# A change to a kernel

A Trainium2 kernel in raw Bass. Each change is traced through the code before it is run; then its result is given, and at the end why.

## The inputs

From the reference program:

~~~python
D_MODEL = 1024
BATCH = 1
SEQ = 256
DEPTH = 2
N_HEADS = 8
N_KV_HEADS = 2
HEAD_DIM = 64
GQA_GROUP = N_HEADS // N_KV_HEADS
ATTN_WIDTH = N_HEADS * HEAD_DIM
KV_WIDTH = N_KV_HEADS * HEAD_DIM
WINDOW = 128
BLOCK = 128
ROPE_THETA = 500000.0
ROT_DIM = HEAD_DIM // 4
POOL_SIZES = (2, 4, 8, 16)
POOL_WIDTH = D_MODEL // 2
POOL_GROUP = POOL_WIDTH // len(POOL_SIZES)
N_BRANCHES = 2
IN_WIDTH = ATTN_WIDTH + 2 * KV_WIDTH + POOL_WIDTH + N_BRANCHES * D_MODEL
D_FF = 2816
EPS = 1e-6
SSD_D_INNER = D_MODEL
SSD_HEADDIM = 64
SSD_HEADS = SSD_D_INNER // SSD_HEADDIM
SSD_GROUPS = 2
SSD_HPG = SSD_HEADS // SSD_GROUPS
SSD_STATE = 128
SSD_CONV = 4
SSD_CHUNK = 128
SSD_CONV_DIM = SSD_D_INNER + 2 * SSD_GROUPS * SSD_STATE
RET_HEADS = 4
RET_QK_DIM = 128
RET_HEAD_V = D_MODEL // RET_HEADS
RET_CHUNK = 128
ROPE_BASE = 10000.0
ATT_Q_HEADS = 16
ATT_KV_HEADS = 2
ATT_GROUP = ATT_Q_HEADS // ATT_KV_HEADS
ATT_HEAD_DIM = D_MODEL // ATT_Q_HEADS
ATT_BLOCK = 128
REL_BUCKETS = 32
def setup_inputs(seed=0):
    out = dict(first_inputs(seed))
    for name, value in second_inputs(seed + 1).items():
        if name != "x":
            out[name + "_2"] = value
    return out
def setup_inputs(seed=0):
    import zlib
    import numpy as np
    out = dict(_drawn_inputs(seed))
    spreads = {}
    factors = {'b_gate': 5.766, 'attn_sink': 8.0, 'attn_sinks_2': 6.973}
    for name, (base, spread) in spreads.items():
        noise = np.random.default_rng([zlib.crc32(name.encode()), seed]).standard_normal(out[name].shape)
        drawn = base * np.exp(spread * noise) if base else spread * noise
        out[name] = __import__('jax').numpy.asarray(drawn.astype(out[name].dtype))
    for name, factor in factors.items():
        out[name] = (out[name] * factor).astype(out[name].dtype)
    return out
~~~

## The kernel

This version passes the check below. Parts that the changes do not touch are left out, as marked.

~~~python
from contextlib import ExitStack
import numpy as np
import concourse.bass as bass
from concourse import mybir
ALU = mybir.AluOpType
ACT = mybir.ActivationFunctionType
AX = mybir.AxisListType
F32 = mybir.dt.float32
F32R = mybir.dt.float32r
ds = bass.ds
P = 128
EPS = 1e-6
# ... lines 13 to 23 left out
                if isinstance(places, int):
                    places = [(k + i) % n for i in range(places)]
                for i, place in enumerate(places):
                    self.total[place] += 1
                    self.at[name, i] = (place, self.total[place])
                k = places[-1] + 1
    def use(self, name, i=0):
        return self.at[name, i]
MIXER_UNITS = (21, 56)
# ... lines 33 to 39 stand in the diff
SPLITS = (
    [("mixp", 2), ("turn_y", 4)],
    [("turn_r", 4), ("turn_s", 4), ("turn_y", 4)],
)
CHUNKS = (
    [("q", (0,)), ("kv", (1,)), ("p", (0,)), ("gate", (1, 0, 1)), ("pv0", (0,)), ("gate_b", (1,)), ("br_p", (1, 1)),
     ("br_a", (0, 1))],
    [("rqk", (0, 1)), ("akv", (0,)), ("aq", (1, 0)), ("rv", (1, 0)), ("rg", (1, 0)), ("gate_r", (1, 0)), ("pv0", (1,)),
     ("br_r", (0, 1)), ("gate_a0", (0,)), ("pv1", (1,)), ("gate_a1", (0,)), ("xbc", (1, 0, 1)), ("br_a", (0, 1)),
# ... lines 49 to 67 left out
    last = {}
# ... lines 69 to 73 left out
        last=last,
        work=Table(4, every(WORK)),
# ... lines 76 to 81 left out
def build(nc, a):
    depth, dm, d_ff = a["ffn1_w1"].shape
    kd = dm // P
    half = dm // 2
# ... lines 86 to 102 left out
    with ExitStack() as ctx:
        def sb(name, shape, dt=F32):
            return ctx.enter_context(nc.sbuf_tensor(name, shape, dt))
        def sem(name):
            return ctx.enter_context(nc.semaphore(name))
# ... lines 108 to 115 left out
        after = nc.alloc_sbuf_tensor_at("after", [P, 16, 2, P], F32, offset=nc.sbuf_base - 2 * kd * 2 * P * 4)
        ident = sb("ident", [P, P])
        field = sb("field", [P, 14400])
# ... lines 119 to 142 left out
        decay = blk[:, 0:1024].rearrange("p (h q) -> p h q", h=4)
        rope2 = blk[:, 1024:1536].rearrange("p (r s n) -> p r s n", r=2, s=2)
        rel_bias = blk[:, 1536:5632].rearrange("p (h k) -> p h k", h=16)
        work = [ctx.enter_context(nc.psum_tensor(f"work{i}", [P, 512], F32)) for i in range(4)]
# ... lines 147 to 153 left out
        A = dict(
            gate=[view(0, 2, dm), view(2048, 2, dm)],
            qk=view(4096, 2, 640), v=view(5888, 2, P),
            p=view(6144, 2, 512),
            qT=view(7168, 8, 2 * P), e=lambda g, r, hp: view(9216 + 512 * (4 * r + hp), 2, 2 * P), pooled=view(13312, 4, 2 * P),
# ... lines 159 to 162 left out
        R = dict(qk=view(2048, 2, dm), v=view(4096, 2, dm), g=view(6144, 2, dm), qT=view(8192, 8, 2 * P),
# ... lines 164 to 172 left out
        B = dict(q=view(11776, 2, dm), oT=view(11776, 4, 2 * P), k=view(13824, 2, P), v=view(14080, 2, P),
                 kk=view(2048, 2, 2, P), kT=view(3072, 2, 2 * P), qT=view(8192, 8, 2 * P), gate=view(9728, 2, dm), e=places)
# ... lines 175 to 197 left out
        work_filled = [sem(f"work_filled{i}") for i in range(4)]
# ... lines 199 to 212 left out
        chunk_read = [sem(f"chunk_read{i}") for i in range(2)]
        exponents_bounded = sem("exponents_bounded")
        dve_step = sem("dve_step")
        rows_ready = sem("rows_ready")
# ... lines 217 to 222 left out
        probs_turned_low = sem("probs_turned_low")
        pv_done = sem("pv_done")
        out_hi = sem("out_hi")
        out_split = sem("out_split")
        gate_ready = sem("gate_ready")
        mixed_ready = sem("mixed_ready")
        table_ready = sem("table_ready")
        scratch_stored = sem("scratch_stored")
# ... lines 231 to 236 stand in the diff
        padded_ready = sem("padded_ready")
        conv_ready = sem("conv_ready")
        xc_ready = sem("xc_ready")
        sums_ready = sem("sums_ready")
        sums_stored = sem("sums_stored")
        sums_loaded = [sem(f"sums_loaded{i}") for i in range(4)]
        after_ready = sem("after_ready")
        decay_ready = sem("decay_ready")
# ... lines 245 to 269 left out
        def count(kind, block, l, name, i=0):
            return T[kind].use((block, l, name), i)
# ... lines 272 to 304 left out
        def chunk_count(block, l, name, i=0, r=1):
            pair, n = count("chunks", block, l, name, i)
            return pair, n * 2 + (r + 1)
        def hidden_slot(step):
            return 0 if step % 2 else 2
        def events(block, l, per, k):
            return l * per[block] + (per[0] * depth if block else 0) + k
        PASSES, ROWS, GATES = (1, 2), (0, 2), (8, 12)
        def key_tiles(block, r):
            return 2 if not block or r else 1
        def gain(name):
            return {"f1": 0, "m": 8, "f2": 16, "s": 24, "ret": 32}[name]
        block_ = ctx.enter_context(nc.Block())
        @block_.sync
        def _(sp):
            def load(pos, parts):
# ... lines 321 to 324 left out
                for dst, src in parts(raw[:, at, :]):
                    sp.dma_start(dst, src).then_inc(raw_loaded[at], 16)
# ... lines 327 to 329 left out
            def gate_up(block, name, l, j, k0):
                wg, wu, off, _ = w_f[block, name]
                def parts(dst):
                    d = dst.rearrange("p (t s n) -> p t s n", t=4, s=2)
# ... lines 334 to 336 left out
            def down(block, name, l, j):
                wd = a[w_f[block, name][3]].rearrange("l (t p) n -> l t p n", p=P)
                def parts(dst):
                    d = dst.rearrange("p (t n) -> p t n", t=2)
                    return tuple((d[:, t, :], wd[l, j * 2 + t, :, :]) for t in range(2))
                return parts
            def small(block, l, name):
# ... lines 344 to 348 left out
                if block:
                    src = {"f1": "ffn1_post_g_2", "f2": "ffn2_post_g_2", "m": "mix_post_g_2"}[name]
                    sp.dma_start(post[:, :], a[src][ds(l, 1), :].partition_broadcast(P)).then_inc(post_loaded, 16)
# ... lines 352 to 357 left out
            def mixer_small(block, l):
                if not block:
                    for dst, src in ((band, "band"), (window, "window")):
                        sp.dma_start(dst, a[src]).then_inc(blk_loaded, 16)
# ... lines 362 to 367 left out
            def ffn(block, name, l, between=lambda j: None):
# ... lines 369 to 371 left out
                else:
                    for t in (0, 2):
                        for dst, src in gate_up(block, name, l, 0, 0)(raw[:, 0, :]):
                            sp.dma_start(dst[:, t:t + 2, :], src[:, t:t + 2, :]) \
# ... lines 376 to 387 left out
            def whole(name, l, k0, c0, cols=512, kts=4):
                def parts(dst):
                    d = dst[:, 0:kts * cols].rearrange("p (t n) -> p t n", t=kts)
# ... lines 391 to 408 left out
            def mixer2(l):
# ... lines 410 to 415 left out
                def branch(i, between=lambda: None):
                    w = a["w_branch_2"].rearrange("l m (t p) n -> l m p t n", p=P)
                    for c in range(2):
                        for k in (0, 4):
                            def parts(dst, c=c, k=k):
                                d = dst.rearrange("p (t n) -> p t n", t=4)
# ... lines 422 to 441 left out
                def again():
                    pair, n = chunk_count(1, l, "gate_r", 1)
                    sp.wait_ge(chunk_read[pair], n)
# ... lines 445 to 463 left out
            def second_block(j):
                if j == 1:
                    for dst, src in ((decay, a["decay"]), (rope2, a["rope2"])):
                        sp.dma_start(dst, src).then_inc(blk_loaded, 16)
# ... lines 468 to 479 left out
            for r in range(2):
                for c in range(2):
                    sp.wait_ge(h_ready, h_count(len(stages), r, c))
                    sp.dma_start(a["out"][0, r * P:(r + 1) * P, c * half:(c + 1) * half],
                                 h[:, r, c * half:(c + 1) * half]).then_inc(stored, 16)
            sp.wait_ge(stored, 64)
        @block_.gpsimd
        def _(pool):
# ... lines 488 to 490 left out
            def power(dst, src, n):
                nc.gpsimd.tensor_tensor(dst, src, minus_half[:, 0:1], ALU.pow).then_inc(rs_ready, 1)
# ... lines 493 to 540 left out
        def _(pe):
# ... lines 542 to 555 left out
            def turn(block, l, name, src, pairs, wait):
                for i in pairs:
# ... lines 558 to 560 left out
                    transposes(bank, src, 2 * i * P).then_inc(work_filled[bank], 1)
            def turned(block, l, name, i):
                bank, n = count("work", block, l, name, i)
                pe.wait_ge(work_read[bank], n + 1)
# ... lines 565 to 670 left out
            def part(block, l, name, i, q, pos, r, x, kts=4, cols=512, units=2, turn_name=None):
                pair, n = count("chunks", block, l, name, i)
                if q == 0:
                    pe.wait_ge(chunk_read[pair], n * 2 - 1 + r)
                slot, nu = unit_count(pos)
                pe.wait_ge(unit_split[slot], nu + 1)
                for t in range(kts):
                    kt = kts * q + t
                    if turn_name and r == 0 and kt % 2 == 0:
                        turned(block, l, turn_name, kt // 2)
# ... lines 681 to 687 left out
            def project_out(block, l, pos):
                def rows(c, q, r, turn_name=None):
# ... lines 690 to 692 left out
                    if q == 0:
                        pair, n = T["last"][block, l][r]
                        pe.wait_ge(chunk_read[pair], n + c + 1)
                    for t in range(4):
                        kt = 4 * q + t
                        if turn_name and kt % 2 == 0:
                            turned(block, l, turn_name, kt // 2)
# ... lines 700 to 711 left out
            def fill(block, l, name, i=0):
                bank, n = count("work", block, l, name, i)
                pe.wait_ge(work_read[bank], n)
                return work[bank], work_filled[bank]
# ... lines 716 to 729 left out
            def probs_turned(block, l, g, r, e):
                nk = key_tiles(block, r)
                for hp in range(4):
                    bank, filled = fill(block, l, f"probsT{g}{r}", hp)
                    pe.wait_ge(probs_scaled, events(block, l, [8 * n for n in PASSES], 8 * g + 4 * r + hp + 1))
# ... lines 735 to 739 left out
            def values(block, l, g, r, e, v, kv):
                nk = key_tiles(block, r)
                pair, n = count("chunks", block, l, f"pv{g}")
                pe.wait_ge(chunk_read[pair], n * 2)
                if not block and not r:
                    pe.wait_ge(probs_turned_low, l + 1)
                for i in range(0, 4, 2):
                    for s in range(2):
                        if block or r:
                            turned(block, l, f"probsT{g}{r}", i + s)
# ... lines 750 to 758 left out
            def turn_mixed(block, l, c):
                turn(block, l, "turn_y", mixed2 if block else A["gate"][0], (2 * c, 2 * c + 1), lambda i: pe.wait_ge(
                    mixed_ready, events(block, l, (4, 4), 2 * c + 2)))
            def mixer1(l):
# ... lines 763 to 769 left out
                def both(name, i, q):
                    for r in range(2):
                        rows(name, i, q, r)
# ... lines 773 to 775 left out
                both("gate", 0, 0)
                pe.wait_ge(blk_loaded, events(0, l, (48, 48), 48))
                pair, n = chunk_count(0, l, "p")
                pe.wait_ge(chunk_read[pair], n)
# ... lines 780 to 789 left out
                for i in range(2):
                    bank, filled = fill(0, l, "mixp", i)
                    turned(0, l, "pool", i)
# ... lines 793 to 797 left out
                both("gate", 1, 0)
                pe.wait_ge(qk_turned, l + 1)
                scores(0, l, 0, 0, lambda hp: A["qT"][:, hp, :], lambda hp: A["qT"][:, 4 + hp // 2, :])
                both("gate", 1, 1)
                scores(0, l, 0, 1, lambda hp: A["qT"][:, hp, :], lambda hp: A["qT"][:, 4 + hp // 2, :])
                both("gate", 2, 0)
                both("gate", 2, 1)
                both("gate_b", 0, 0)
                both("gate_b", 0, 1)
                probs_turned(0, l, 0, 1, A["e"])
                turned(0, l, "mixp", 0)
                turned(0, l, "mixp", 1)
                both("br_p", 0, 0)
# ... lines 811 to 814 left out
                pair, n = chunk_count(0, l, "pv0")
                pe.wait_ge(chunk_read[pair], n)
                both("br_a", 0, 0)
# ... lines 818 to 821 left out
            def mixer2(l):
# ... lines 823 to 826 left out
                def transposed(name, src, tiles, k0=0):
                    for i in range(tiles // 2):
                        bank, n = count("work", 1, l, name, k0 + i)
                        pe.wait_ge(work_read[bank], n)
                        transposes(bank, src, 2 * i * P).then_inc(work_filled[bank], 1)
                def half(name, c, q, first, r, x=xt, turn_name=None):
                    part(1, l, name, c, q, m + first + q, r, x, turn_name=turn_name)
                def both(name, c, q, first, x=xt, turn_name=None):
                    for r in range(2):
                        half(name, c, q, first, r, x, turn_name)
                pair, _ = count("chunks", 1, l, "rqk")
                first_chunk(number[1, l, "m"], m, lambda r: acc[2 * pair + r][:, :])
                chunk("rqk", 1, 2)
# ... lines 840 to 867 stand in the diff
                    probs_turned(1, l, g, r, B["e"])
                def gather(g, r):
                    values(1, l, g, r, B["e"], B["v"], lambda hp: g)
                attend(0, 0)
                chunk("rg", 0, 14)
                for c in range(2):
                    pair, n = chunk_count(1, l, "rv", c)
                    pe.wait_ge(chunk_read[pair], n)
                for i in range(4):
                    r, hp = divmod(i, 2)
                    bank, filled = fill(1, l, "ret", i)
                    for s in range(2):
                        hd = 2 * hp + s
                        turned(1, l, "decay", hd)
                        v = slice(hd * 256, hd * 256 + 256)
                        last = nc.tensor.matmul(bank[:, s * 256:(s + 1) * 256], R["w"][:, hd, r * P:(r + 1) * P],
                                                R["v"][:, 0, v], start=True, stop=not r)
                        if r:
                            last = nc.tensor.matmul(bank[:, s * 256:(s + 1) * 256], R["w"][:, hd, 2 * P:3 * P],
                                                    R["v"][:, 1, v], start=False, stop=True)
# ... lines 888 to 890 left out
                both("gate_r", 0, 0, 18)
                attend(0, 1)
                both("gate_r", 0, 1, 18)
                both("gate_r", 1, 0, 20)
                gather(0, 0)
                turn(1, l, "turn_r", R["g"], range(4), lambda i: pe.wait_ge(ret_ready, l + 1))
                both("gate_r", 1, 1, 20)
                turn_probs(0, 1)
                both("br_r", 0, 0, 22, yt, "turn_r")
                gather(0, 1)
                attend(1, 0)
                both("br_r", 0, 1, 22, yt, "turn_r")
                both("br_r", 1, 0, 24, yt)
                attend(1, 1)
                both("br_r", 1, 1, 24, yt)
                both("gate_a0", 0, 0, 26)
                turn_probs(1, 0)
                both("gate_a0", 0, 1, 26)
                gather(1, 0)
                turn_probs(1, 1)
                both("gate_a1", 0, 0, 28)
                gather(1, 1)
                both("gate_a1", 0, 1, 28)
# ... lines 914 to 923 left out
                def turn_xbc(pairs):
                    for i in pairs:
                        bank, n = count("work", 1, l, "xbcT", i)
                        pe.wait_ge(work_read[bank], n)
                        transposes(bank, S["rows"], 2 * i * P).then_inc(work_filled[bank], 1)
                pe.wait_ge(out_split, l + 1)
                both("br_a", 0, 0, 36, yt)
                pair, n = chunk_count(1, l, "xbc", 2)
                pe.wait_ge(chunk_read[pair], n)
                turn_xbc(range(4))
                pair, n = chunk_count(1, l, "pv1")
                pe.wait_ge(chunk_read[pair], n)
                both("br_a", 0, 1, 36, yt)
# ... lines 937 to 948 left out
                both("z", 1, 0, 42)
                turn_xs(1)
                both("z", 1, 1, 42)
# ... lines 952 to 964 left out
                def weigh(hd):
                    pair, n = count("chunks", 1, l, "ys", hd // 8)
                    if hd % 8 == 0:
                        pe.wait_ge(chunk_read[pair], n * 2)
# ... lines 969 to 977 left out
                half("gate_s", 0, 0, 44, 0)
                half("gate_s", 0, 0, 44, 1)
                carried()
                heads(range(0, 3))
                half("gate_s", 0, 1, 44, 0)
                heads(range(3, 6))
                half("gate_s", 0, 1, 44, 1)
                heads(range(6, 8))
                half("gate_s", 1, 0, 46, 0)
                heads(range(8, 11))
                half("gate_s", 1, 0, 46, 1)
                heads(range(11, 16))
                half("gate_s", 1, 1, 46, 0)
                turn(1, l, "turn_s", S["y"], range(4), lambda i: pe.wait_ge(y_ready, 2 * l + (1 + i // 2)))
                half("gate_s", 1, 1, 46, 1)
                chunk("br_s", 0, 48, yt, "turn_s")
                both("br_s", 1, 0, 50, yt)
                turn_mixed(1, l, 0)
                both("br_s", 1, 1, 50, yt)
# ... lines 997 to 1003 left out
        def _(act):
# ... lines 1005 to 1020 left out
            def turn_hi(block, l, name, pairs, dst, k0, scale):
                for i in pairs:
                    bank, n = count("work", block, l, name, i)
                    act.wait_ge(work_filled[bank], n)
                    for t in range(2):
                        s = vec[:, scale[2 * i + t]:scale[2 * i + t] + 1] if isinstance(scale, list) else scale
                        last = nc.scalar.activation(dst[:, k0 + 2 * i + t, :], work[bank][:, t * 256:(t + 1) * 256],
                                                    ACT.Copy, scale=s)
                    last.then_inc(hi_turned, 1)
            def squares(src, k, to):
                for r in range(2):
                    last = nc.scalar.activation(to[:, r * dm:(r + 1) * dm], src[:, r, :], ACT.Square,
# ... lines 1033 to 1037 left out
            def square_out(stage, pos, r):
                slot, n = used_count(pos, r)
                summed, m = half_count(stage, r)
                for c in range(2):
# ... lines 1042 to 1046 left out
                    nc.scalar.activation(junk[:, i * half:(i + 1) * half], acc[i][:, :], ACT.Square,
                                         scale=dm ** -0.5, accum_out=sq[:, i:i + 1]).then_inc(out_squared, 1)
            def square_added(r):
                for c in range(2):
                    act.wait_ge(h_added, 2 * r + c + 1)
                    i = 2 * r + c
                    last = nc.scalar.activation(junk[:, i * half:(i + 1) * half], h[:, r, c * half:(c + 1) * half],
# ... lines 1054 to 1165 left out
            def take(block, l, name, i, pos, parts, func=ACT.Copy):
                pair, _ = count("chunks", block, l, name, i)
                for r in range(2):
                    slot, n = used_count(pos, r)
                    act.wait_ge(unit_used[slot], n)
                    for cols, dst in parts:
                        last = nc.scalar.activation(dst(r), acc[2 * pair + r][:, cols], func, scale=rs[:, r:r + 1])
                    last.then_inc(chunk_read[pair], 1)
            def copy_bank(block, l, name, i, dst):
                bank, n = count("work", block, l, name, i)
                act.wait_ge(work_filled[bank], n)
                nc.scalar.copy(dst, work[bank][:, :].rearrange("p (t n) -> p t n", t=2)).then_inc(work_read[bank], 1)
            def gate(block, l, name, i, g, k):
                pair, _ = count("chunks", block, l, name, i)
                for r in range(2):
                    act.wait_ge(chunk_read[pair], chunk_count(block, l, name, i, r)[1])
                    nc.scalar.activation(g[:, r, :], g[:, r, :], ACT.Tanh, scale=0.5).then_inc(gate_ready, 1)
            def softmax(block, l, g, r, e):
                cols = P * key_tiles(block, r)
                act.wait_ge(tops_ready, events(block, l, [2 * n for n in PASSES], 2 * g + r + 1))
# ... lines 1186 to 1192 left out
            def scale_probs(block, l, g, r, e):
                act.wait_ge(inv_ready, events(block, l, [2 * n for n in PASSES], 2 * g + r + 1))
# ... lines 1195 to 1199 left out
            def values_high(block, l, g):
                pair, _ = count("chunks", block, l, f"pv{g}")
                for c in range(2):
                    act.wait_ge(pv_done, events(block, l, [4 * n for n in PASSES], 4 * g + 2 + c + 1))
                    nc.scalar.copy(yt_hi[:, 4 + 2 * c:6 + 2 * c, :], acc[2 * pair + c][:, :].rearrange("p (t n) -> p t n", t=2)) \
                        .then_inc(out_hi, 1)
            def copy_probs(block, l, g, r, e):
                n = 2 * P * key_tiles(block, r)
                for hp in range(4):
                    bank, m = count("work", block, l, f"probsT{g}{r}", hp)
                    act.wait_ge(work_filled[bank], m)
                    nc.scalar.copy(e(g, r, hp).rearrange("p s n -> p (s n)"), work[bank][:, 0:n]).then_inc(work_read[bank], 1)
            def mixer1(l):
                m = first_unit[0, l, "m"]
                at = [m + 4]
                def through(u):
                    while at[0] <= m + u:
                        split(at[0])
                        at[0] += 1
                act.wait_ge(scratch_stored, 16 * PIECES)
                act.wait_ge(rs_ready, norm_count(0, l, "pre_m", 1))
                take(0, l, "q", 0, m + 1, [(slice(0, 512), lambda r: A["qk"][:, r, 0:512])])
                through(5)
                take(0, l, "kv", 0, m + 2, [(slice(0, P), lambda r: A["qk"][:, r, 512:640]),
# ... lines 1224 to 1227 left out
                for i in range(2):
                    copy_bank(0, l, "pool", i, A["pooled"][:, 2 * i:2 * i + 2, :])
# ... lines 1230 to 1253 left out
            def mixer2(l):
# ... lines 1255 to 1260 left out
                def through(u):
                    ahead(m + u + 1 - at[0])
                def rows(name, c, last, dst, func=ACT.Copy):
                    take(1, l, name, c, m + last, [(slice(0, 512), lambda r: dst[:, r, c * 512:(c + 1) * 512])], func)
                ahead(1)
                act.wait_ge(rs_ready, norm_count(1, l, "pre_m", 1))
                rows("rqk", 0, 1, R["qk"])
                through(5)
                rows("rqk", 1, 3, R["qk"])
                through(6)
                take(1, l, "akv", 0, m + 5, [(slice(0, P), lambda r: B["k"][:, r, :]),
                                             (slice(P, 2 * P), lambda r: B["v"][:, r, :]),
                                             (slice(2 * P, KV), lambda r: dt_x[:, r, :])])
                through(8)
# ... lines 1275 to 1288 stand in the diff
                softmax(1, l, 0, 0, B["e"])
                act.wait_ge(dt_abs_ready, l + 1)
                nc.scalar.activation(dt_e[:, :, :], dt_abs[:, :, :], ACT.Exp, scale=-1.0)
                nc.scalar.activation(a_exp, row[:, 16:32], ACT.Exp).then_inc(dt_exp_ready, 1)
                through(17)
                scale_probs(1, l, 0, 0, B["e"])
                rows("rg", 0, 15, R["g"], ACT.Silu)
                through(19)
                rows("rg", 1, 17, R["g"], ACT.Silu)
                copy_probs(1, l, 0, 0, B["e"])
                through(21)
                softmax(1, l, 0, 1, B["e"])
                through(22)
                gate(1, l, "gate_r", 0, mixed2[:, :, 0:512], 0)
                scale_probs(1, l, 0, 1, B["e"])
                turn_hi(1, l, "turn_r", range(4), yt_hi, 0, [gain("ret") + t for t in range(kd)])
                through(23)
                copy_probs(1, l, 0, 1, B["e"])
# ... lines 1307 to 1309 left out
                for c in range(2):
                    act.wait_ge(pv_done, events(1, l, [4 * n for n in PASSES], 2 + c + 1))
                    nc.scalar.copy(B["oT"][:, 2 * c:2 * c + 2, :], acc[2 * pair + c][:, :].rearrange("p (t n) -> p t n", t=2)) \
                        .then_inc(chunk_read[pair], 1)
                through(25)
                softmax(1, l, 1, 0, B["e"])
                through(27)
                scale_probs(1, l, 1, 0, B["e"])
                softmax(1, l, 1, 1, B["e"])
                through(28)
                scale_probs(1, l, 1, 1, B["e"])
                through(29)
                copy_probs(1, l, 1, 0, B["e"])
                slot, n = used_count(m + 25)
                act.wait_ge(unit_used[slot], n)
                pair, n = chunk_count(1, l, "pv0")
                act.wait_ge(chunk_read[pair], n)
                nc.scalar.copy(yt_hi[:, 0:4, :], B["oT"]).then_inc(out_hi, 1)
                through(30)
                copy_probs(1, l, 1, 1, B["e"])
                gate(1, l, "gate_a0", 0, B["gate"][:, :, 0:512], 4)
                values_high(1, l, 1)
                through(32)
                gate(1, l, "gate_a1", 0, B["gate"][:, :, 512:1024], 6)
# ... lines 1334 to 1340 left out
                def take_xbc(i):
                    bank, n = count("work", 1, l, "xbcT", i)
                    act.wait_ge(work_filled[bank], n)
# ... lines 1344 to 1424 left out
        def _(dve):
# ... lines 1426 to 1430 left out
            for i in range(2):
                dve.sem_inc(chunk_read[i], 2)
# ... lines 1433 to 1475 left out
            def add(stage, pos, r, by, signal):
                for c in range(2):
                    summed(stage, pos, r, c)
                    hh = h[:, r, c * half:(c + 1) * half]
# ... lines 1480 to 1556 left out
            def ffn(block, name, l):
# ... lines 1558 to 1566 left out
                def turn_blocks(step):
                    dve.wait_ge(hidden_ready, silus_before + 2 * step + 2)
                    for i in range(4):
                        for o in range(4):
                            src = hid[32 * i:32 * i + 32, :, :].rearrange("p r (t n) -> p t r n", t=2)
                            dst = hid_t[32 * o:32 * o + 32, :, :].rearrange("p t (r n) -> p t r n", r=2)
# ... lines 1573 to 1618 left out
            def add_bias(block, l, name, i, pos, g, slot_, c, rows=range(2)):
                pair, _ = count("chunks", block, l, name, i)
                for r in rows:
                    slot, n = used_count(pos, r)
                    dve.wait_ge(unit_used[slot], n)
                    nc.vector.scalar_tensor_tensor(g[:, r, :], acc[2 * pair + r][:, :], rs[:, r:r + 1],
                                                   bias[:, slot_, c * half:(c + 1) * half], ALU.mult, ALU.add) \
                        .then_inc(chunk_read[pair], 1)
            def place_k(kk, k):
                for r in range(2):
                    last = nc.vector.tensor_copy(kk[:, r, :, :].rearrange("p g (s d) -> p g s d", s=2),
                                                 k(r).rearrange("p (g d) -> p g d", g=2).unsqueeze(2).broadcast_to([P, 2, 2, 64]))
                return last
            def mask_scores(block, l, g, r, e, by_head, sink):
                cols = P * key_tiles(block, r)
                for hp in range(4):
                    bank, n = count("work", block, l, f"scores{g}{r}", hp)
                    dve.wait_ge(work_filled[bank], n)
# ... lines 1637 to 1648 left out
            def values_low(block, l, g):
                pair, _ = count("chunks", block, l, f"pv{g}")
                for c in range(2):
                    dve.wait_ge(out_hi, events(block, l, (2, 3), (block + c + 1)))
                    nc.vector.tensor_tensor(yt_lo[:, 4 + 2 * c:6 + 2 * c, :],
                                            acc[2 * pair + c][:, :].rearrange("p (t n) -> p t n", t=2),
                                            yt_hi[:, 4 + 2 * c:6 + 2 * c, :].bitcast(F32), ALU.subtract) \
                        .then_inc(chunk_read[pair], 1)
            def gated(block, l, name, c, pos, g, k, rows=range(2)):
                pair, _ = count("chunks", block, l, name, c)
                dve.wait_ge(gate_ready, events(block, l, GATES, k))
                for r in rows:
                    slot, n = used_count(pos, r)
                    dve.wait_ge(unit_used[slot], n)
                    gg = g[:, r, c * half:(c + 1) * half]
                    nc.vector.scalar_tensor_tensor(gg, gg, 1.0, acc[2 * pair + r][:, :], ALU.add, ALU.mult) \
                        .then_inc(chunk_read[pair], 1)
            def mixer1(l):
# ... lines 1667 to 1670 left out
                def through(u):
                    while at[0] <= m + u:
                        split(at[0])
                        at[0] += 1
# ... lines 1675 to 1677 left out
                def turn_q():
                    for o in range(4):
                        for i in range(4):
                            x = A["qk"][32 * i:32 * i + 32, :, 0:512].rearrange("p r (t n) -> p t r n", t=4)
                            y = A["qT"][32 * o:32 * o + 32, 0:4, :].rearrange("p t (r n) -> p t r n", r=2)
                            nc.vector.transpose(y[:, :, :, 32 * i:32 * i + 32], x[:, :, :, 32 * o:32 * o + 32])
                def turn_k():
                    for o in range(4):
                        c = 32 * (o % 2)
                        for i in range(4):
                            x = A["qk"][32 * i:32 * i + 32, :, 512:640].rearrange("p r (g n) -> p g r n", g=2)
                            y = A["qT"][32 * o:32 * o + 32, 4:6, :].rearrange("p g (r n) -> p g r n", r=2)
                            last = nc.vector.transpose(y[:, :, :, 32 * i:32 * i + 32], x[:, :, :, c:c + 32])
                    last.then_inc(qk_turned, 1)
                def turn_probs(outs):
                    dve.wait_ge(probs_scaled, events(0, l, [8 * n for n in PASSES], 4))
                    for o in outs:
# ... lines 1695 to 1701 left out
                pair, n = chunk_count(0, l, "kv")
                dve.wait_ge(chunk_read[pair], n)
                heads = [A["qk"][:, r, :].rearrange("p (h d) -> p h d", d=64) for r in range(2)]
# ... lines 1705 to 1719 left out
                dve.wait_ge(bias_loaded[0], events(0, l, (16, 32), 16))
# ... lines 1721 to 1724 left out
                dve.wait_ge(blk_loaded, events(0, l, (48, 48), 48))
# ... lines 1726 to 1730 left out
                dve.wait_ge(bias_loaded[1], events(0, l, (16, 16), 16))
# ... lines 1732 to 1745 left out
                for c in range(2):
                    for r in range(2):
                        gated(0, l, "br_a", c, m + 15 + c, A["gate"][0], 2 * c + 2, (r,))
                        pair, n = chunk_count(0, l, "br_a", c, r)
                        dve.wait_ge(chunk_read[pair], n)
                        g = [A["gate"][i][:, r, c * half:(c + 1) * half] for i in range(2)]
# ... lines 1752 to 1756 left out
            def mixer2(l):
# ... lines 1758 to 1765 left out
                def through(u):
                    ahead(m + u + 1 - at[0])
# ... lines 1768 to 1770 left out
                pair, n = chunk_count(1, l, "rqk", 1)
                dve.wait_ge(chunk_read[pair], n)
                pair, n = chunk_count(1, l, "rqk", 0)
                dve.wait_ge(chunk_read[pair], n)
                for r in range(2):
                    x = R["qk"][:, r, :].rearrange("p (h d) -> p h d", h=8)
                    a_, b_ = R["rope"]
                    wide = lambda i, c0, c1: rope2[:, r, i, c0:c1].unsqueeze(1).broadcast_to([P, 8, c1 - c0])
                    mark(tt(a_, x, wide(0, 0, P), ALU.mult))
                    mark(tt(b_[:, :, 0:64], x[:, :, 64:P], wide(1, 0, 64), ALU.mult))
                    mark(tt(b_[:, :, 64:P], x[:, :, 0:64], wide(1, 64, P), ALU.mult))
                    settle()
                    last = tt(x, a_, b_, ALU.add)
                    if not r:
                        mark(last)
# ... lines 1786 to 1791 stand in the diff
                mark(tt(dt_x, dt_x, row[:, 0:16].unsqueeze(1).broadcast_to([P, 2, 16]), ALU.add))
# ... lines 1793 to 1800 stand in the diff
                    bank, n = count("work", 1, l, "decay", i)
                    dve.wait_ge(work_filled[bank], n)
# ... lines 1803 to 1808 stand in the diff
                                row[:, 48 + 8 * g:56 + 8 * g])
                mask(0, 0)
                through(17)
                for i in range(4):
                    bank, n = count("work", 1, l, "ret", i)
                    dve.wait_ge(work_filled[bank], n)
                    for s in range(2):
                        mark(nc.vector.bn_stats(bn[:, 2 * i + s, :], work[bank][:, s * 256:(s + 1) * 256]))
                settle()
# ... lines 1818 to 1821 left out
                for i in range(4):
                    r, hp = divmod(i, 2)
                    bank, n = count("work", 1, l, "ret", i)
                    for s in range(2):
                        hd = 2 * hp + s
                        last = ts(R["v"][:, r, hd * 256:(hd + 1) * 256], work[bank][:, s * 256:(s + 1) * 256],
# ... lines 1828 to 1830 left out
                for c in range(2):
                    pair, n = chunk_count(1, l, "rg", c)
                    dve.wait_ge(chunk_read[pair], n)
                dve.wait_ge(ret_rstd_ready, l + 1)
                for i in range(4):
                    bank, n = count("work", 1, l, "ret", i)
                    dve.wait_ge(work_read[bank], n + 1)
                for r in range(2):
                    for hd in range(4):
                        g = R["g"][:, r, hd * 256:(hd + 1) * 256]
                        last = stt(g, R["v"][:, r, hd * 256:(hd + 1) * 256], ret_rstd[:, 4 * r + hd:4 * r + hd + 1], g,
# ... lines 1842 to 1846 left out
                dve.wait_ge(bias_loaded[0], events(1, l, (16, 32), 16))
                add_bias(1, l, "gate_r", 0, m + 19, mixed2[:, :, 0:512], 0, 0)
                through(22)
                turn_lo(1, l, "turn_r", range(4), yt_hi, yt_lo, 0, [gain("ret") + t for t in range(kd)])
# ... lines 1851 to 1861 left out
                dve.wait_ge(bias_loaded[1], events(1, l, (16, 16), 16))
                add_bias(1, l, "gate_a0", 0, m + 27, B["gate"][:, :, 0:512], 1, 0)
                through(30)
                dve.wait_ge(out_hi, events(1, l, (2, 3), 1))
                tt(yt_lo[:, 0:4, :], B["oT"], yt_hi[:, 0:4, :].bitcast(F32), ALU.subtract).then_inc(out_split, 1)
                values_low(1, l, 1)
                through(31)
                add_bias(1, l, "gate_a1", 0, m + 29, B["gate"][:, :, 512:1024], 1, 1)
# ... lines 1870 to 1895 left out
                dve.wait_ge(work_filled[bank], n)
# ... lines 1897 to 1917 left out
                def mix_a(c):
                    for name in ("br_r", "br_a"):
                        pair, n = chunk_count(1, l, name, c)
                        dve.wait_ge(chunk_read[pair], n)
                    g = [x[:, :, c * half:(c + 1) * half] for x in (mixed2, B["gate"])]
# ... lines 1923 to 1925 left out
                gated(1, l, "br_a", 0, m + 37, B["gate"], 6)
                mix_a(0)
                convolve(1)
                gated(1, l, "br_a", 1, m + 39, B["gate"], 8)
# ... lines 1930 to 1934 left out
                def rows_xs(c):
                    for r in range(2):
                        bank, n = count("work", 1, l, "xsT", 2 * c + r)
                        dve.wait_ge(work_filled[bank], n)
                        src = work[bank][:, :].rearrange("p (h d) -> p h d", h=8)
                        put = lambda k: S[k][:, r, c * 512:(c + 1) * 512].rearrange("p (h d) -> p h d", h=8)
                        by = lambda v: v.unsqueeze(2).broadcast_to([P, 8, 64])
                        mark(tt(put("xdt"), src, by(dt[:, r, 8 * c:8 * c + 8]), ALU.mult))
                        tt(put("skip"), src, by(row[:, 32 + 8 * c:40 + 8 * c]), ALU.mult).then_inc(work_read[bank], 1)
# ... lines 1944 to 1949 left out
                for g in range(2):
                    bank, n = count("work", 1, l, "cb", g)
                    dve.wait_ge(work_filled[bank], n)
                    if not g:
                        dve.wait_ge(work_filled[count("work", 1, l, "cb", 1)[0]], count("work", 1, l, "cb", 1)[1])
                    blocks = work[bank][:, 0:3 * P].rearrange("p (i q) -> p i q", i=3)[:, 0:3:2, :]
                    tt(S["cb"][:, g, 0:2 * P].rearrange("p (i q) -> p i q", i=2), blocks,
# ... lines 1957 to 1961 left out
                def carry(g):
                    bank, n = count("work", 1, l, "mid", g)
                    dve.wait_ge(work_filled[bank], n)
# ... lines 1965 to 1975 left out
                def skipped(g):
# ... lines 1977 to 1980 left out
                    for r in range(2):
                        tt(S["y"][:, r, c], acc[2 * pair + r][:, :], S["skip"][:, r, c], ALU.add) \
                            .then_inc(chunk_read[pair], 1)
                def outputs(g):
                    c = slice(g * 512, (g + 1) * 512)
                    pair, n = chunk_count(1, l, "ys", g)
                    dve.wait_ge(chunk_read[pair], n)
                    if not g:
                        for z in range(2):
                            pair, n = chunk_count(1, l, "z", z)
                            dve.wait_ge(chunk_read[pair], n)
# ... lines 1992 to 2008 left out
                dve.wait_ge(bias_loaded[0], events(1, l, (16, 32), 32))
# ... lines 2010 to 2026 left out
                dve.wait_ge(gate_ready, events(1, l, GATES, 12))
# ... lines 2028 to 2030 left out
                for c in range(2):
                    pair, _ = count("chunks", 1, l, "br_s", c)
                    for r in range(2):
# ... lines 2034 to 2036 left out
                        stt(gg, acc[2 * pair + r][:, :], rp[:, r:r + 1], gg, ALU.mult, ALU.mult) \
                            .then_inc(chunk_read[pair], 1)
                    pair, n = chunk_count(1, l, "br_s", c)
                    dve.wait_ge(chunk_read[pair], n)
# ... lines 2041 to 2053 left out
def constants():
# ... lines 2055 to 2057 left out
    def rope(base, n):
        c, s = np.cos(ang(base, n)).astype(f), np.sin(ang(base, n)).astype(f)
        both = np.stack([np.concatenate([c, c], 1), np.concatenate([-s, s], 1)], 1)
        return np.ascontiguousarray(both.reshape(2, P, 2, n).transpose(1, 0, 2, 3), dtype=f)
# ... lines 2062 to 2069 left out
    decay = np.stack([np.where(diff >= 0, np.exp(np.maximum(diff, 0) * np.log(1.0 - 2.0 ** (-5.0 - i))), 0.0)
# ... lines 2071 to 2117 left out
~~~

## The check

Each version is built for the chip and then run in the instruction-level simulator with its race detector on. The run must end, and the outputs must be finite and agree with the reference within bounds. A version can fail by a data race, a semaphore race, a deadlock, NaN or inf, wrong values, a read of memory that it has not written, or a refusal by the build. The simulator fills memory that was never written with NaN and refuses most reads of bytes that still belong to an earlier tile.

## Change 1, to the kernel above

~~~diff
--- before.py
+++ after.py
@@ -33,7 +33,7 @@
 WORK = (
     [("pool", 2), ("mixp", 2), ("scores00", 4), ("scores01", 4), ("probsT01", 4),
      ("turn_y", 4)],
-    [("rqkT", 4), ("decay", 4), ("qkT", 5), ("scores00", 4), ("ret", 4), ("probsT00", 4), ("scores01", 4), ("turn_r", 4),
+    [("decay", 4), ("qkT", 1), ("scores00", 4), ("ret", 4), ("probsT00", 4), ("scores01", 4), ("turn_r", 4),
      ("probsT01", 4), ("scores10", 4), ("scores11", 4), ("probsT10", 4), ("probsT11", 4),
      ("acs", 1), ("xbcT", 6), ("xsT", 4), ("cb", 2), ("mid", 2), ("turn_s", 4), ("turn_y", 4)],
 )
@@ -231,6 +231,8 @@
         ret_var_ready = sem("ret_var_ready")
         ret_rstd_ready = sem("ret_rstd_ready")
         ret_ready = sem("ret_ready")
+        rqk_turned = sem("rqk_turned")
+        att_turned = sem("att_turned")
         dt_abs_ready = sem("dt_abs_ready")
         dt_exp_ready = sem("dt_exp_ready")
         da_ready = sem("da_ready")
@@ -840,28 +842,23 @@
                 chunk("akv", 0, 4, cols=KV)
                 chunk("aq", 0, 6)
                 chunk("aq", 1, 8)
-                pe.wait_ge(rows_ready, events(1, l, ROWS, 1))
-                transposed("rqkT", R["qk"], 8)
-                half("rv", 0, 0, 10, 0)
-                half("rv", 0, 0, 10, 1)
+                both("rv", 0, 0, 10)
+                both("rv", 0, 1, 10)
+                pe.wait_ge(rqk_turned, l + 1)
                 for i in range(4):
                     bank, filled = fill(1, l, "decay", i)
-                    turned(1, l, "rqkT", i // 2)
-                    turned(1, l, "rqkT", 2 + i // 2)
                     nc.tensor.matmul(bank[:, 0:2 * P], R["qT"][:, 4 + i, 0:P], R["qT"][:, i, :], start=True, stop=True)
                     nc.tensor.matmul(bank[:, 2 * P:3 * P], R["qT"][:, 4 + i, P:2 * P], R["qT"][:, i, P:2 * P],
                                      start=True, stop=True).then_inc(filled, 1)
-                both("rv", 0, 1, 10)
                 for c in range(2):
                     pair, n = chunk_count(1, l, "aq", c)
                     pe.wait_ge(chunk_read[pair], n)
-                transposed("qkT", B["q"], 8)
                 both("rv", 1, 0, 12)
                 pe.wait_ge(rows_ready, events(1, l, ROWS, 2))
-                transposed("qkT", B["kk"].rearrange("p r g n -> p r (g n)"), 2, 4)
+                transposed("qkT", B["kk"].rearrange("p r g n -> p r (g n)"), 2)
                 both("rv", 1, 1, 12)
-                for i in range(5):
-                    turned(1, l, "qkT", i)
+                turned(1, l, "qkT", 0)
+                pe.wait_ge(att_turned, l + 1)
                 def attend(g, r):
                     scores(1, l, g, r, lambda hp: B["qT"][:, 4 * g + hp, :], lambda hp: B["kT"][:, g, :])
                 def turn_probs(g, r):
@@ -1275,14 +1272,10 @@
                 rows("aq", 0, 7, B["q"])
                 through(10)
                 rows("aq", 1, 9, B["q"])
-                for i in range(4):
-                    copy_bank(1, l, "rqkT", i, R["qT"][:, 2 * i:2 * i + 2, :])
                 through(13)
                 rows("rv", 0, 11, R["v"])
-                for i in range(4):
-                    copy_bank(1, l, "qkT", i, B["qT"][:, 2 * i:2 * i + 2, :])
                 through(14)
-                copy_bank(1, l, "qkT", 4, B["kT"])
+                copy_bank(1, l, "qkT", 0, B["kT"])
                 through(15)
                 rows("rv", 1, 13, R["v"])
                 through(16)
@@ -1786,6 +1779,15 @@
                         settle()
                         through(8)
                 last.then_inc(rows_ready, 1)
+                def blocks(src, dst, outs):
+                    for o in outs:
+                        for i in range(4):
+                            x = src[32 * i:32 * i + 32, :, :].rearrange("p r (t n) -> p t r n", t=8)
+                            y = dst[32 * o:32 * o + 32, :, :].rearrange("p t (r n) -> p t r n", r=2)
+                            last = nc.vector.transpose(y[:, :, :, 32 * i:32 * i + 32], x[:, :, :, 32 * o:32 * o + 32])
+                    return last
+                dve.wait_ge(rows_ready, events(1, l, ROWS, 1))
+                blocks(R["qk"], R["qT"], (0,))
                 through(9)
                 pair, n = chunk_count(1, l, "akv")
                 dve.wait_ge(chunk_read[pair], n)
@@ -1793,8 +1795,7 @@
                 settle()
                 stt(dt_abs, dt_x, -1.0, dt_x, ALU.mult, ALU.max).then_inc(dt_abs_ready, 1)
                 through(11)
-                bank, n = count("work", 1, l, "rqkT", 3)
-                dve.wait_ge(work_filled[bank], n)
+                blocks(R["qk"], R["qT"], (1, 2, 3)).then_inc(rqk_turned, 1)
                 place_k(B["kk"], lambda r: B["k"][:, r, :]).then_inc(rows_ready, 1)
                 through(12)
                 for i in range(4):
@@ -1803,6 +1804,13 @@
                     tt(R["w"][:, i, 0:2 * P], work[bank][:, 0:2 * P], decay[:, i, :], ALU.mult)
                     tt(R["w"][:, i, 2 * P:3 * P], work[bank][:, 2 * P:3 * P], decay[:, i, 0:P], ALU.mult) \
                         .then_inc(work_read[bank], 1)
+                through(13)
+                for c in range(2):
+                    pair, n = chunk_count(1, l, "aq", c)
+                    dve.wait_ge(chunk_read[pair], n)
+                blocks(B["q"], B["qT"], (0, 1))
+                through(14)
+                blocks(B["q"], B["qT"], (2, 3)).then_inc(att_turned, 1)
                 through(15)
                 def mask(g, r):
                     mask_scores(1, l, g, r, B["e"], lambda r, hs: rel_bias[:, 8 * g:8 * g + 8, (0 if r else P):2 * P][:, hs, :],
~~~

### Trace

1. The hunks, in order.
- `WORK`: drops `("rqkT", 4)`; `qkT` goes from 5 uses to 1. Touches the rotation of the four `work` banks and the counts of `work_filled` and `work_read`.
- Semaphores: adds `rqk_turned` and `att_turned`.
- PE `mixer2`: drops the `rows_ready` wait, the `rqkT` transposes and eight `turned` waits; moves `both("rv", 0, 1, 10)` before `decay`; waits on the two new semaphores; `qkT` index 4 becomes 0.
- ACT `mixer2`: drops eight `copy_bank` calls into `R["qT"]` and `B["qT"]`; the `kT` copy uses index 0.
- DVE, first hunk: adds `blocks`, a wait on `rows_ready`, and `blocks(R["qk"], R["qT"], (0,))`.
- DVE, second hunk: the wait on `work_filled` of `rqkT` 3 is replaced by `blocks(..., (1, 2, 3)).then_inc(rqk_turned, 1)`.
- DVE, third hunk: waits on `chunk_read` of `aq`, then `blocks(B["q"], B["qT"], ...)` and `att_turned`.

2. Extents in `field`, in fp32 columns, taking `view(o, a, b)` as a·b columns from o. `R["qk"]` 2048–4095; `R["v"]` 4096–6143; `R["g"]` 6144–8191; `R["qT"]` 8192–10239; `B["qT"]` 8192–10239; `B["q"]` 11776–13823; `B["kk"]` 2048–2559; `B["kT"]` 3072–3583. Among these, three overlaps matter: `kk` and `kT` lie inside `R["qk"]`, and the two `qT` views are the same bytes. The places of `R["w"]`, `R["rope"]` and `B["e"]` are left out.

3. Bank rotation. An integer entry starts at `k = places[-1] + 1`. Removing four uses and then four more leaves k modulo 4 unchanged: old `qkT` 4 sat at k+12, new `qkT` 0 sits at k+4, the same bank. Each bank loses two fills and two reads per layer, on the PE and ACT sides alike, and the counts come from the table, so they shrink together.

4. Does `blocks` build the transpose? `x` is partitions 32i.., shape [32, t=8, r=2, n=128], sliced at columns 32o; `y` is partitions 32o.., [32, 8, 2, 128], sliced at 32i. For o=0, i=0: token 0..31, feature t·128+0..31 lands at partition 0..31, column r·128+0..31. For o=1, i=2: tokens 64..95, features 32..63 land at partitions 32..63, columns 64..95. For o=3, i=3 both are 96..127. So `dst[f, t, r·128+p] = src[p, r, t·128+f]`, which is the layout `R["qT"][:, 4 + i, 0:P]` needs as a stationary operand. The Trainium skill, page "VectorE: DVE Perf Modes", gives the DVE transpose as 32×32 blocks into SBUF, and says that a same-engine read after write is not safe without a semaphore. The operands are SBUF, fp32, one input, dim 0 the partition, three free dims: legal.

5. First `blocks` call, neighbours on DVE. Before it: `last = tt(x, a_, b_, ALU.add)` writes `R["qk"]`; r=0 is settled, r=1 carries `last.then_inc(rows_ready, 1)`. `events(1, l, ROWS, 1)` = 2l + 0 + 1: 1 for l=0, 3 for l=1. The new `dve.wait_ge(rows_ready, ...)` waits for exactly that increment, which closes the read after write. The destination's earlier reader is PE, the `scores` of the previous layer on `B["qT"]`; DVE's opening wait on `chunk_read` of `rqk` follows PE work issued after those matmuls.

6. What did the removed DVE wait protect? `dve.wait_ge(work_filled[bank], n)` for `rqkT` 3 stood directly before `place_k(B["kk"], ...)`. It made the write of columns 2048–2559 wait until the last transpose had finished reading `R["qk"]`. The readers are now the DVE transposes. For r=0 they read columns 2048 + t·128 + 32o..; o=3, t=0..3 covers 2144–2175, 2272–2303, 2400–2431, 2528–2559.

7. What now stands between those reads and the write? The printed lines are adjacent: `blocks(R["qk"], R["qT"], (1, 2, 3)).then_inc(rqk_turned, 1)` and then `place_k(B["kk"], ...)`. `place_k` holds two `tensor_copy` instructions and no wait. The r=0 copy writes 2048–2303 on all 128 partitions, the r=1 copy 2304–2559. The last transpose (o=3, i=3) reads partitions 96..127 at 2144–2175 and 2272–2303, which the very next instruction overwrites. `rqk_turned` is waited on by PE only; DVE has no `settle()` or wait here. The Trainium skill, page "PSUM — Partial Sum Buffer", calls the VectorE queue strict FIFO, which is issue order; the VectorE page describes instructions that start before earlier ones have finished unless held. By its model the copy (input and output from quadrant 0, after quadrant 3) would be held, but that is a model of timing, not a semaphore edge. So a write after read on `field` has no wait between its two sides, in both layers, on every schedule. Contrast step 5, where the same-engine pair received an explicit wait.

8. `kT` over `R["qk"]`. ACT writes 3072–3583 in `copy_bank(1, l, "qkT", 0, B["kT"])` after `work_filled`. That fill follows `pe.wait_ge(rows_ready, events(1, l, ROWS, 2))` and, earlier on PE, `pe.wait_ge(rqk_turned, l + 1)`, which fires on completion of the last transpose. ACT's write is therefore behind the DVE reads.

9. `B["qT"]` over `R["qT"]`. DVE waits on `work_filled` for `decay` 0..3, incremented by the second matmul of each trip; matmuls complete in program order. All PE reads of `R["qT"]` end before the new `blocks(B["q"], ...)`. The earlier DVE writes of those bytes are behind the chain `rqk_turned`, PE, `work_filled`. `B["q"]` is written by ACT's `rows("aq", ...)`, and the new `chunk_read` waits cover both halves. A later increment of that pair needs `rv`, whose `part` waits on the `aq` count first, so the count is met by the right increments.

10. `B["oT"]` overwrites 11776–12799 of `B["q"]` from ACT after `pv_done`, which PE raises after `pe.wait_ge(att_turned, l + 1)`; ordered.

11. Deadlock? PE reaches `rqk_turned` after units m+10 and m+11. `ahead(m + u + 1 - at[0])` makes `through(11)` split up to m+11, and it precedes the increment. DVE `through(12)` precedes the `decay` waits; if its slot needs a unit to be used, PE has now used m+11 earlier than before. `through(13)` and `through(14)` precede `att_turned`, and PE finishes units m+12 and m+13 before waiting. `split` and the slot count are left out. Both new semaphores gain 1 per layer and are waited at l+1: 1, then 2. No printed cycle appears.

12. Weighing. Layout, counts and cross-engine orders close in steps 3 to 5 and 8 to 11. The open place is step 7: the one wait that guarded `place_k` is gone, and the overlap of `B["kk"]` with `R["qk"]` is certain from the offsets. It is first met in block 1, layer 0. If the detector counts DVE queue order as enough for a write after read, the version passes with right values; the printed `tt` and `transpose` sequences show same-engine write-only neighbours without waits, which leaves that possible. The forecast is a data race between the last transposes and the `place_k` copy.

Verdict before the run: it fails with a data race (chance of passing: 42 in 100).

### Result

The version failed with a data race.

~~~text
RaceCondition: Single-core race (core 0)
WRITE(field) without proper synchronization with prior op READ(field) which is DVE instruction #1600, but this WRITE is only synchronized with DVE instructions through #1596.
Prior Instruction I-20017 : DVE StreamTranspose out=[dt.float32@field_set+468992:[[14400, 32], [128, 16], [1, 32]]] in=[dt.float32@field_set+2080:[[14400, 32], [128, 8], [1024, 2], [1, 32]]] 
Current Instruction I-20029 : DVE TensorCopy out=[dt.float32@field_set+2048:[[14400, 128], [1, 256]]] in=[dt.float32@field_set+13824:[[14400, 128], [64, 2], [0, 2], [1, 64]]] 
~~~

## Trying a fix

Step 7 found this: read #1600 (column 2080, output on partition 32) is the first transpose of `blocks(R["qk"], R["qT"], (1, 2, 3))`, and the write at 2048 is `place_k`, ordered only through #1596. A DVE wait on the last transpose's increment must separate them.

~~~diff
--- before.py
+++ after.py
@@ -1797,4 +1797,5 @@
                 through(11)
                 blocks(R["qk"], R["qT"], (1, 2, 3)).then_inc(rqk_turned, 1)
+                dve.wait_ge(rqk_turned, l + 1)
                 place_k(B["kk"], lambda r: B["k"][:, r, :]).then_inc(rows_ready, 1)
                 through(12)
~~~

The last of the twelve transposes raises `rqk_turned` to l + 1, so the wait puts all reads of `R["qk"]` before both copies. It depends only on earlier DVE work, so it adds no cycle, and no count changes. `blocks(B["q"], ...)` already stands behind the `decay` waits, and its later overwriters behind `att_turned`. The remaining risk is a second fault in left-out lines, such as another view over the transposed bytes. A pass is likely. Chance of passing: 86 in 100.

The patched version passed the check.

The patched version passed in the simulator, not on a chip, so the race is gone and the run shows no second fault behind it. The patch cures the fault with one edge on the last transpose's completion and keeps all of the change. The same run covers `blocks(B["q"], ...)`, which needed no further wait.

## Why change 1 failed

For the race detector, DVE queue order does not order a write after an earlier DVE read; this rule comes from the message. Before the change, `dve.wait_ge(work_filled[bank], n)` on `rqkT` 3 guarded `place_k` against PE's reads. Harm on a chip is not settled: the Trainium skill, page "VectorE: DVE Perf Modes", measures stale same-engine reads after writes, and its model would hold this copy.

The trace in hindsight. The verdict was right. Step 7 decided it, on the overlap of step 2 and the removed wait of step 6. It singled out the last transpose, while the message names the first of that call, equally unordered. Step 1 is false in "eight `turned` waits": eight `rqkT` waits go, and the five `qkT` waits become one, so twelve go in all. It also omits that PE drops `transposed("qkT", B["q"], 8)`. Step 5 is wrong to give the previous layer's `scores` as the earlier reader of the destination: `B["gate"]` (`view(9728, 2, dm)`) covers columns 9728–10239 of `R["qT"]`, an overlap that step 2 does not list, and DVE reads them later, in `gated(1, l, "br_a", 0, m + 37, B["gate"], 6)`. The patched version shows no race there. The failing run settles step 12's doubt about queue order. The orders of steps 8 to 11 needed no change in the patched version. Step 2 assumed the left-out `view`; the columns in the message agree with it. Steps 3, 5 and 11 rested on left-out lines (`Table`, `scores`, `split`).

To carry over. When a change moves the reader of an aliased SBUF view onto the engine that later overwrites it and drops the old cross-engine wait, check that a wait on the reader's completion, direct or through a chain of waits, or an explicit drain of that engine, still comes before the overwriting instruction; the race detector does not accept DVE queue order for that.
